# A change to a kernel

A Trainium2 kernel in raw Bass. Each change is traced through the code before it is run; then its result is given, and at the end why.

## The inputs

From the reference program:

~~~python
D_MODEL = 1024
BATCH = 1
SEQ = 256
DEPTH = 2
CHUNK = 64
N_META = 16
Q_BLOCK = 128
N_A = max(1, DEPTH // 2)
N_B = DEPTH - N_A
N_HEADS = 8
A_HEAD_DIM = D_MODEL // N_HEADS
A_KV_HEADS = 2
IDX_HEADS = 8
IDX_DIM = 64
TOPK_MAX = 256
A_Q = N_HEADS * A_HEAD_DIM
A_KV = A_KV_HEADS * A_HEAD_DIM
A_IDXQ = IDX_HEADS * IDX_DIM
A_SPLITS = [A_Q, A_Q + A_KV, A_Q + 2 * A_KV, A_Q + 2 * A_KV + A_IDXQ,
            A_Q + 2 * A_KV + A_IDXQ + IDX_DIM]
A_IN = A_Q + 2 * A_KV + A_IDXQ + IDX_DIM + IDX_HEADS
B_HEAD_DIM = D_MODEL // (2 * N_HEADS)
B_V_DIM = 2 * B_HEAD_DIM
B_Q = 2 * N_HEADS * B_HEAD_DIM
B_KV = 2 * N_HEADS * B_HEAD_DIM + N_HEADS * B_V_DIM
REL_BUCKETS = 32
REL_MAX_DIST = 128
D_FF = 2816
CONV_W = 3
EPS = 1e-6
NEG_INF = -1e30
FAR_CHUNK = 1 << 30
N_A_2 = DEPTH // 2
N_B_2 = DEPTH - N_A_2
GMLP_BLOCK = 128
GATE_DIM = 2 * D_MODEL
A_GROUPS = 8
A_GROUP_DIM = GATE_DIM // A_GROUPS
B_HEADS = 8
QK_NOPE = 128
QK_ROPE = 64
V_HEAD = 128
Q_LORA = 384
KV_LORA = 256
def setup_inputs(seed=0):
    out = dict(first_inputs(seed))
    for name, value in second_inputs(seed + 1).items():
        if name != "x":
            out[name + "_2"] = value
    return out
def setup_inputs(seed=0):
    import zlib
    import numpy as np
    out = dict(_drawn_inputs(seed))
    spreads = {}
    factors = {'qn_a': 3.452,
     'kn_a': 3.548,
     'lam_q1': 8.0,
     'conv_b': 4.437,
     'a_ln_v_g_2': 6.651,
     'a_ln_v_b_2': 8.0,
     'b_q_norm_g_2': 8.0,
     'kv_src_norm_g_2': 5.405,
     'kv_a_norm_g_2': 4.799}
    for name, (base, spread) in spreads.items():
        noise = np.random.default_rng([zlib.crc32(name.encode()), seed]).standard_normal(out[name].shape)
        drawn = base * np.exp(spread * noise) if base else spread * noise
        out[name] = __import__('jax').numpy.asarray(drawn.astype(out[name].dtype))
    for name, factor in factors.items():
        out[name] = (out[name] * factor).astype(out[name].dtype)
    return out
~~~

## The kernel

This version passes the check below. Parts that the changes do not touch are left out, as marked.

~~~python
import numpy as np
import concourse.bass as bass
from concourse import mybir
from contextlib import ExitStack
F32 = mybir.dt.float32
F32R = mybir.dt.float32r
I32 = mybir.dt.int32
ALU = mybir.AluOpType
ACT = mybir.ActivationFunctionType
AX = mybir.AxisListType
P = 128
D = 1024
DT = D // P
META = 16
T = META + 256
TOK = {"A": (META, META + P), "B": (META + P, T), "M": (0, META)}
TT = {"A": 0, "B": 1, "M": 2}
H = 8
# ... lines 19 to 31 left out
R = 4
# ... lines 33 to 38 left out
_at, VC = 0, {}
# ... lines 40 to 43 left out
    VC[_name] = _at
    _at += _n
NV = _at
C_ID, C_SWAP, C_INV, C_HS, C_SIGN = 0, 128, 256, 257, 259
NCONST = 260
# ... lines 49 to 66 left out
TILES_C = []
for _kind, _c in BLOCKS_C:
    TILES_C += [(_kind, _c, _half) for _half in range(2 if _kind in "nv" else 1)]
_n, _t = 0, 4
for _s in STAGES:
    _s.n0, _s.t0 = _n, _t
    _n += _s.blocks
    _t += _s.tiles
NBLOCKS = _n
_slot, ARRIVED = [0] * R, []
for _s in STAGES:
    for _j in range(_s.blocks):
        _slot[len(ARRIVED) % R] += 96 if _s.name == "cq" and BLOCKS_C[_j][0] == "r" else 32
        ARRIVED.append(_slot[len(ARRIVED) % R])
SPLITS = {"in": 0, "up0": 8, "kvb": 16, "qb": 24, "up1": 32, "gv": 40, "gu": 40, "mlp0": 48,
          "kva": 56, "qa": 64, "mlp1": 72}
NORM = {"in": 0, "up0": 1, "kvb": 2, "up1": 3, "gv": 4, "mlp0": 5, "kva": 6, "mlp1": 7, "out": 8}
CONV_IN, CONV_OUT = [0, META - (CONV - 1)], [0, META]
# ... lines 85 to 94 left out
for _p in range(1, 4):
    for _n, _o in enumerate((3, 5, 7, 9)):
        SUMS_B[12 * _p + _o] = [4 * _p + _n]
SQUARED_B = [j for j, (kind, _) in enumerate(TILES_B) if kind != "v"]
# ... lines 99 to 114 left out
def build(nc, x, meta, table, w_in_a, w_o_a, w_kv_b, w_q_b, w_o_b, w_up, w_down, a_w_in, a_w_s,
          a_b_s, a_w_out, b_w_q_a, b_w_q_b, b_w_o, kv_w_a, kv_w_b, mlp_w1, mlp_w2, positions,
          vecs, lams, consts, onehot, out):
    with ExitStack() as ctx:
        def sb(name, shape, dt=F32):
            return ctx.enter_context(nc.sbuf_tensor(name, shape, dt))
        def sem(name):
            return ctx.enter_context(nc.semaphore(name))
# ... lines 123 to 125 left out
        xh, xl = split_x[:, 0, :, :], split_x[:, 1, :, :]
        wide_h, wide_l = split_w[:, 0, :], split_w[:, 1, :]
        w_raw = sb("w_raw", [P, R, 1024])
        w_hi, w_lo = sb("w_hi", [P, R, 1024], F32R), sb("w_lo", [P, R, 1024], F32R)
# ... lines 130 to 133 left out
        vec = sb("vec", [P, NV])
        cst = sb("cst", [P, NCONST])
        ones = sb("ones", [P, P])
        neg_half = sb("neg_half", [P, 48])
        acc, sq_t = sb("acc", [P, T]), sb("sq_t", [P, T])
        rb = sb("rb", [P, T])
        small = sb("small", [P, 402])
        bank = [ctx.enter_context(nc.psum_tensor(f"bank{i}", [P, 512], F32)) for i in range(8)]
        stream, misc = bank[:4], bank[4:]
# ... lines 143 to 145 left out
        ident = cst[:, C_ID:C_ID + P]
        swap = cst[:, C_SWAP:C_SWAP + P]
        headcol = cst[:, C_HS:C_HS + 2]
        x_nat = skew[:, 0:3072].rearrange("p (t d) -> p t d", t=3)
# ... lines 150 to 164 left out
        def rcol(inst, tt, what=None):
# ... lines 166 to 173 left out
        S = {k: sem(k) for k in (
# ... lines 175 to 179 left out
        raw_loaded = [sem(f"raw_loaded{i}") for i in range(R)]
        steps = {"dve": 0, "pool": 0}
        def done(eng, ins, which):
            steps[which] += 1
            ins.then_inc(S[which + "_step"], 1)
            eng.wait_ge(S[which + "_step"], steps[which])
        def loads(name, i, j):
            def kt(w, k0, k1, c, n, c0=0, i_per=0):
                src = w[k0 * P:k1 * P, col(i, i_per, c, n)].rearrange("(k p) m -> p k m", p=P)
# ... lines 189 to 305 left out
        (wi_turned, idx_relu, rel_read, idx_sc, a_sq, a_ssq, v_turned, fk_ready, v_read, fk_spread,
# ... lines 307 to 310 left out
         idx_used, ob_sum, skew_masked) = [sem(k) for k in names]
        fq_ready, half_added = sem("fq_ready"), sem("half_added")
        meta_pair = sem("meta_pair")
        c_half, c_keys = sem("c_half"), sem("c_keys")
        kp_parted = sem("kp_parted")
        om_squared, om_summed, om_mean, om_fac, om_spread, om_copied, om_scaled, om_hi, om_lo = [
            sem(k) for k in ("om_squared om_summed om_mean om_fac om_spread om_copied om_scaled "
# ... lines 318 to 323 stand in the diff
        ffn = {k: sem(f"ffn_{k}") for k in ("cin", "ca", "cd", "silu", "gated", "hi", "lo")}
        mlp = {k: sem(f"mlp_{k}") for k in ("hi", "sq", "lo")}
        def fac(buf, r, tt):
            return buf[:, 3 * r + tt:3 * r + tt + 1]
        def facs(buf, r0, n, tt):
            return buf[:, 3 * r0 + tt:3 * (r0 + n - 1) + tt + 1:3]
        att_sems = [sem("att_" + k) for k in (
# ... lines 331 to 333 left out
        class Att:
            def __init__(self, name, maps, base, meta, fq):
                self.name, self.maps, self.base, self.meta, self.fq = name, maps, base, meta, fq
                self.ob = {"a": 0, "b": 8, "c": 8}[name]
                self.units = [(hh, qt) for qt in "AB" for hh in range(H)]
                if name == "b":
                    self.units = [(hh, qt) for hh in range(H) for qt in "AB"]
                if name == "c":
                    self.units = [(2 * i + e, qt) for i in range(4) for qt in "AB" for e in range(2)]
# ... lines 343 to 345 left out
            def keys(self, qt):
                lo = META if self.name == "c" else 0
                return lo, TOK[qt][1]
            def blocks(self, qt):
                own = {"A": ["A"], "B": ["A", "B"]}[qt]
                return own if self.name == "c" else own + ["M"]
        def half_heads(att, buf, r0, tt=None):
            v = buf[:, 0:24 * att.maps].rearrange("p (m x) -> p m x", m=att.maps)
# ... lines 354 to 362 left out
            eng.wait_ge(att.ol, att.ob + 8)
            if att.name == "a":
                eng.wait_ge(att.mo, att.meta + 1)
        SKEW_IN = 16 * P // SHIFTS
        INDEX = {6: [0, 1], 7: [2, 3, 4], 8: [5, 6, 7], 9: [8, 9], 10: [10, 11], 11: [12, 13],
# ... lines 368 to 374 stand in the diff
                return raw, lambda buf: buf[:, n % R, :]
# ... lines 376 to 381 stand in the diff
            return bk[:, P * (u % 2):P * (u % 2 + 1)]
        def lg_b(u):
            if u in (12, 14):
                return [stream[2][:, 144 * m:144 * (m + 1)] for m in range(2)]
            return LG_B
# ... lines 387 to 392 left out
        def bank_c(e):
            return stream[2 + e % 2]
        TURNED_C = misc[3]
        def tiles_before(e, keys):
            return sum((kind == "n") == keys for kind, _, _ in TILES_C[:e])
# ... lines 398 to 401 left out
        OUT_BANK = misc[0:3] + [stream[(ST["mlpd1"].t0 + 4) % R]]
        def out_columns(q, half):
            return vbuf[:, 1024 * q + 512 * half:1024 * q + 512 * (half + 1)]
        def unit_step(x):
            return divmod(x - UNIT0_B, 3) if x >= UNIT0_B else (-1, -1)
# ... lines 407 to 413 stand in the diff
        META_TP = {"a": stream[3], "b": SUM_B[:, 3 * P:4 * P]}
        META_OUT, META_SUM, META_FAC = SUM_B[:, 0:P], SUM_B[:, 3 * P:3 * P + 1], SUM_B[:, P:2 * P]
        bias_a = {"A": vbuf[:, 0:8 * 144].rearrange("p (h x) -> p h x", h=8),
                  "B": vbuf[:, 2944:2944 + 8 * T].rearrange("p (h x) -> p h x", h=8)}
        def sweep(eng, s, group, peel=None, straight=False):
# ... lines 419 to 424 left out
                    for g in range(4):
                        group(s, i, g)
            else:
                for g in range(s.groups):
                    group(s, None, g)
# ... lines 430 to 437 stand in the diff
                    sp.wait_ge(S["lo_ready"], at(i, per, n - R + 1))
                kind = BLOCKS_C[j][0] if s.name == "cq" else ""
                w = 512 if kind in ("n", "v") else WIDTH.get(s.name, P)
                slot = w_raw[:, n % R, :].rearrange("p (k m) -> p k m", m=w)
                for (k0, k1, c0, c1), src in loads(s.name, i, j):
                    dst = slot[:, k0:k1, c0:c1]
                    if kind in ("n", "v"):
                        dst = slot[:, k0, :].rearrange("p (h c) -> p h c", h=4)
                    if isinstance(src, list):
                        for k, one in enumerate(src):
                            sp.dma_start(slot[:, k0 + k, :].rearrange("p (h c) -> p h c", h=2), one)\
# ... lines 449 to 455 stand in the diff
                    sp.dma_start(lam_sb[0:64, :], lams).then_inc(S["lam_loaded"], 16)
            for s in STAGES:
                sweep(sp, s, lambda s, i, g: [load(s, i, 4 * s.bpg, g * s.bpg + b)
                                              for b in range(s.bpg)], peel=False)
            for half in range(2):
                for q in range(2):
                    sp.wait_ge(out_scaled if q else S["out_copied"], half + 1)
                    sp.dma_start(out[P * q:P * (q + 1), 512 * half:512 * (half + 1)],
                                 out_columns(q, half)).then_inc(S["out_stored"], 16)
            sp.wait_ge(S["out_stored"], 16 * 4)
        @block.tensor
        def _(pe):
            def step(s, i, g, b, body):
                j = g * s.bpg + b
                pe.wait_ge(S["lo_ready"], at(i, 4 * s.bpg, s.n0 + j + 1))
                body((s.n0 + j) % R).then_inc(S["block_done"], 1)
            def mm3(dst, lo, hi, mov_h, mov_l, first, last):
                pe.matmul(dst, lo, mov_h, start=first, stop=False)
                pe.matmul(dst, hi, mov_l, start=False, stop=False)
                return pe.matmul(dst, hi, mov_h, start=False, stop=last)
# ... lines 476 to 478 left out
            def bank_free(s, i, g, k=0):
                pe.wait_ge(S["tile_read"], at(i, 4 * s.tpg, s.t0 + g * s.tpg + k - R + 1))
            def product(s, i, g, mh, ml, t0, ready, nk, both=None, m=P):
                bank_free(s, i, g)
                dst = stream[(s.t0 + g) % R][0:m, 0:T - t0 if both is None else 512]
                for b in range(s.bpg):
                    k0 = 8 * b
                    k1 = min(k0 + 8, nk)
                    def body(slot):
                        for k in range(k0, k1):
                            if i is None:
                                ready(k)
                            w = slice((k - k0) * P, (k - k0) * P + m)
                            if both is None:
                                ins = mm3(dst, w_lo[:, slot, w], w_hi[:, slot, w], mh(k), ml(k),
                                          k == 0, k == nk - 1)
                            else:
                                ins = mm2(dst, w_lo[:, slot, w], w_hi[:, slot, w], mh(k),
                                          both(k), k == 0, k == nk - 1)
                        return ins
                    step(s, i, g, b, body)
            def from_x(s, t0=0):
                base = SPLITS[s.name]
                def ready(k):
                    pe.wait_ge(S["x_lo"], base + k + 1)
                both = (lambda k: split_x[:, :, k, t0:T]) if s.name in HALVES else None
                return dict(mh=lambda k: xh[:, k, t0:T], ml=lambda k: xl[:, k, t0:T], t0=t0,
                            ready=ready, nk=DT, both=both)
            def from_xb(s, t0=0):
                def ready(k):
                    pe.wait_ge(S["x_lo"], SPLITS[s.name] + k + 1)
# ... lines 510 to 525 left out
                tiles = "AB" if t0 else "ABM"
# ... lines 527 to 541 left out
            def head_squares(r0, slot, ssq_sem, sums=misc[2], every_row=False):
# ... lines 543 to 548 left out
            def logits(att, q_of, u):
# ... lines 550 to 559 left out
                if att.name == "a":
                    pe.wait_ge(keep_ready, TT[qt] + 1)
# ... lines 562 to 567 left out
            def turn_probs(att, v):
                hh, qt = att.units[v]
                bk = tp_bank(att, v)
                pe.wait_ge(att.p, att.base + v + 1)
                if att.name == "b":
                    bk = TP_B
# ... lines 574 to 630 left out
            def meta_turn(att):
                pe.wait_ge(att.mp, att.meta + 1)
                for hh in range(H):
                    ins = pe.transpose(META_TP[att.name][0:META, META * hh:META * (hh + 1)],
                                       lg_m[0:META, 0, hh, :], ident[0:META, 0:META])
                ins.then_inc(att.mt, 1)
            def meta_outputs(att, v_of):
# ... lines 638 to 640 left out
                for hh in range(0, H, n):
                    prob, val = pt_m[0:META, hh:hh + n, :], v_of(hh, "M")[0:META, :]
# ... lines 643 to 645 left out
            def meta_sums_b():
                pe.wait_ge(om_squared, 1)
                pe.matmul(META_SUM, meta_sq, ones[:, 0:1], start=True, stop=True)\
                    .then_inc(om_summed, 1)
            def meta_spread_b():
# ... lines 651 to 674 stand in the diff
                pe.matmul(misc[1][:, 64:66], ones[0:64, :], lam_prod[0:64, :],
                          start=True, stop=True).then_inc(S["lam_sums"], 1)
            s = ST["in"]
# ... lines 678 to 684 stand in the diff
                    rb_sums(0, 0)
                if g == 6:
                    pe.wait_ge(S["tile_read"], s.t0 + 6)
                    pe.wait_ge(S["rb_ready"], 1)
                    for q, tt in enumerate("AB"):
                        ins = pe.transpose(misc[3][:, 8 * q:8 * q + 8],
                                           wi[0:8, TOK[tt][0]:TOK[tt][1]], ident[0:8, 0:8])
                    ins.then_inc(wi_turned, 1)
                for n in INDEX.get(g, []):
                    lo, hi = TOK["AB"[n // 8]]
                    if n == 0:
                        pe.wait_ge(rel_read, 1)
                    elif n >= 8:
                        pe.wait_ge(idx_relu, n - 1)
                    elif n >= 3:
# ... lines 700 to 708 left out
                    pe.wait_ge(S["tile_read"], s.t0 + 10)
# ... lines 710 to 732 left out
                pe.wait_ge(S["tile_read"], ST["in"].t0 + 18)
# ... lines 734 to 737 left out
            def up(name, t0, first=None):
                s = ST[name]
                def two_tiles(src):
                    for g in range(2):
                        bank_free(s, None, g)
                    for k0, k1 in ((0, DT - 1), (DT - 1, DT)):
                        for g in range(2):
                            dst = stream[(s.t0 + g) % R][:, 0:512 if src["both"] else T - src["t0"]]
                            slot = (s.n0 + g) % R
                            pe.wait_ge(S["lo_ready"], s.n0 + g + 1)
# ... lines 748 to 758 left out
                            if k1 == DT:
                                ins.then_inc(S["block_done"], 1)
                    rb_sums(NORM[name], t0)
                def group(s, i, g):
                    src = from_x(s, t0 if first is None else first)
# ... lines 764 to 785 left out
                pe.wait_ge(S["tile_read"], s.t0 + j + 1)
# ... lines 787 to 808 left out
            def squares_sums(n):
# ... lines 810 to 818 left out
                c0 = 6 * c if kind == "k" else 48 + 6 * c
# ... lines 820 to 829 left out
                pe.wait_ge(S["tile_read"],
                           s.t0 + (23 if u == 12 else TILES_B.index(("q", hh // 2 + 4)) + 1))
# ... lines 832 to 837 left out
                pe.wait_ge(S["tile_read"], s.t0 + TILES_B.index(("q", p + 4)) + 1)
# ... lines 839 to 849 left out
                    pe.wait_ge(S["tile_read"], s.t0 + 24)
# ... lines 851 to 878 left out
            for j, (kind, c) in enumerate(TILES_B):
                pe.wait_ge(S["tile_read"], s.t0 + j - 1)
                pe.wait_ge(S["lo_ready"], s.n0 + j + 1)
                mh, ml = (xbh, xbl) if kind == "q" else (xh, xl)
                slot = (s.n0 + j) % R
                for k in range(DT):
                    if j == 0:
                        pe.wait_ge(S["x_lo"], SPLITS["kvb"] + k + 1)
                    if j == 3:
                        pe.wait_ge(S["x_lo"], SPLITS["qb"] + k + 1)
# ... lines 889 to 893 left out
                ins.then_inc(S["block_done"], 1)
# ... lines 895 to 902 left out
            pe.wait_ge(S["tile_read"], s.t0 + 24)
# ... lines 904 to 936 left out
            for g in range(3):
# ... lines 938 to 940 left out
                pe.wait_ge(S["lo_ready"], s.n0 + g + 1)
                heads_into(g, 0, 6)
            for g in range(3):
                heads_into(g, 6, 8).then_inc(S["block_done"], 1)
# ... lines 945 to 952 left out
            for g in range(4):
                for k in range(2):
                    bank_free(s, None, g, k)
                for b in range(4):
                    def body(slot):
                        w = w_hi[:, slot, :].rearrange("p (k m) -> p k m", k=2)
                        wl_ = w_lo[:, slot, :].rearrange("p (k m) -> p k m", k=2)
                        for kk in range(2):
                            k = 2 * b + kk
                            if g == 0:
                                pe.wait_ge(S["x_lo"], SPLITS["gv"] + k + 1)
# ... lines 964 to 998 left out
            pe.wait_ge(S["tile_read"], s.t0)
# ... lines 1000 to 1037 left out
                    pe.wait_ge(S["tile_read"], s.t0 - 1 + e)
# ... lines 1039 to 1041 left out
                    pe.wait_ge(S["tile_read"], s.t0 + tiles_before(e - 1, False))
            def block_c(b, halves=(0, 1)):
                kind, c = BLOCKS_C[b]
                slot = (s.n0 + b) % R
                pe.wait_ge(S["lo_ready"], s.n0 + b + 1)
                for half in halves if kind in "nv" else (0,):
                    e = TILES_C.index((kind, c, half))
                    free_c(e)
                    bk = bank_c(e)
# ... lines 1051 to 1070 left out
                    else:
                        ins.then_inc(S["block_done"], 1)
            def swap_c(c):
                pe.wait_ge(S["tile_read"], s.t0 + tiles_before(TILES_C.index(("r", c, 0)) + 1, False))
# ... lines 1075 to 1081 left out
                pe.wait_ge(S["tile_read"],
                           s.t0 + tiles_before(TILES_C.index(("q", hh // 2, 0)) + 1, False))
# ... lines 1084 to 1089 left out
                    pe.wait_ge(S["tile_read"], s.t0 + 2)
                if v == 8:
                    pe.wait_ge(S["tile_read"],
                               s.t0 + tiles_before(TILES_C.index(("v", 1, 1)) + 1, False))
# ... lines 1094 to 1110 left out
            def heads_into(g, k0, k1):
                slot = (wo.n0 + g) % R
# ... lines 1113 to 1117 left out
            def first_heads(g, k0, k1):
                pe.wait_ge(S["tile_read"], wo.t0)
                pe.wait_ge(att_c.ol, att_c.ob + (7 if g == 2 else 6 if k1 == 6 else 4))
                pe.wait_ge(S["lo_ready"], wo.n0 + g + 1)
# ... lines 1122 to 1150 left out
            for g in range(3):
                heads_into(g, 6, 8).then_inc(S["block_done"], 1)
# ... lines 1153 to 1188 left out
        def _(act):
            def prep(s, i, j):
# ... lines 1191 to 1193 left out
                act.wait_ge(raw_loaded[n % R], at(i, 32 * per // R, ARRIVED[n]))
                if i is not None or n >= R:
                    act.wait_ge(S["block_done"], at(i, per, n - R + 1))
                act.activation(w_hi[:, n % R, :], w_raw[:, n % R, :], ACT.Copy)\
                   .then_inc(S["hi_ready"], 1)
# ... lines 1199 to 1205 left out
                act.wait_ge(S["tile_read"], at(i, 4 * s.tpg, s.t0 + g * s.tpg + k + 1))
            def residual(s, i, g):
                name, off = GAIN[s.name]
                read(s, i, g)
                act.activation(seg(xh_flat, i, 4, g, T, 0, T), seg(h_flat, i, 4, g, T, 0, T),
                               ACT.Copy, scale=vcol(name, i, 4, off + g)).then_inc(S["x_hi"], 1)
# ... lines 1212 to 1214 left out
                    act.wait_ge(S["tile_read"], s.t0)
# ... lines 1216 to 1227 left out
            def turned(att, v):
# ... lines 1229 to 1232 left out
                act.activation(pt[:, v % 2, 0:nb, :], tp_bank(att, v)[:, 0:P * nb],
                               ACT.Copy).then_inc(att.pt, 1)
# ... lines 1235 to 1240 left out
            def meta_turned(att):
                act.wait_ge(att.mt, att.meta + 1)
                act.activation(pt_m[0:META, :, :],
                               META_TP[att.name][0:META, 0:P].rearrange("p (h t) -> p h t", h=8),
                               ACT.Copy).then_inc(att.mpt, 1)
            def attention(att, beside=None):
                n = len(att.units)
                own_meta = att.name != "c"
                for u in range(-2, n + 1):
# ... lines 1250 to 1259 left out
                    if u == 12 and own_meta:
                        act.wait_ge(att.mpv, att.meta + 1)
                        act.activation(aoh[:, :, 0:META],
                                       META_LG["a"][0][:, 0:P].rearrange("p (h t) -> p h t", h=8),
                                       ACT.Copy).then_inc(att.mo0, 1)
                    if u >= 2 and u % 2 == 0:
# ... lines 1266 to 1269 left out
                        act.activation(aoh[:, hh:hh + 2, lo:hi],
                                       PV_BANK[w % 2][:, 0:2 * P]
                                       .rearrange("p (h t) -> p h t", h=2),
                                       ACT.Copy).then_inc(att.oh, 1)
# ... lines 1274 to 1293 left out
            def value_b(h):
# ... lines 1295 to 1299 left out
                act.activation(vn_b[0:META, 2, P * h:P * (h + 1)], MB_B[0:META, 2 * P:3 * P],
                               ACT.Copy).then_inc(mb_read, 1)
# ... lines 1302 to 1305 left out
            def squares_b(n):
# ... lines 1307 to 1311 left out
                    act.wait_ge(S["tile_read"], ST["kvb"].t0 + j + 1)
                    act.activation(sq_b[n % 2], qk[:, 8 + c, :], ACT.Square).then_inc(b_sq, 1)
                    return
                act.wait_ge(S["block_done"], ST["kvb"].n0 + j + 1)
# ... lines 1316 to 1323 left out
                act.activation(sq_b[n % 2], stream[2 + j % 2][:, 0:T], ACT.Square).then_inc(b_sq, 1)
                act.wait_ge(b_sq, n + 1)
                act.sem_inc(S["tile_read"], 1)
# ... lines 1327 to 1342 left out
            def last_units_b():
# ... lines 1344 to 1366 left out
                act.activation(meta_fac, META_FAC, ACT.Copy).then_inc(om_copied, 1)
                act.wait_ge(om_scaled, 1)
                act.activation(aoh[:, :, 0:META], meta_out.rearrange("p (h t) -> p h t", h=8),
                               ACT.Copy).then_inc(om_hi, 1)
                square_b(15)
                high_b(6)
# ... lines 1373 to 1404 stand in the diff
                    tt = "ABM"[g - 1]
                    n = TOK[tt][1] - TOK[tt][0]
                    if g > 1:
                        act.wait_ge(x_squared, g - 1)
                    act.activation(scr[0:n, 1088:2112], x_nat[0:n, TT[tt], :], ACT.Square,
                                   accum_out=ms_all[0:n, TT[tt]:TT[tt] + 1]).then_inc(x_squared, 1)
                if g >= 6:
                    if g == 6:
                        act.wait_ge(S["tile_read"], s.t0 + 6)
                        act.wait_ge(x_squared, 3)
                    act.wait_ge(S["block_done"], s.n0 + g + 1)
                    bk = stream[(s.t0 + g) % R][:, 0:T]
                    if g not in (8, 9):
# ... lines 1418 to 1422 left out
                        act.activation(u_ring[:, k % 4, :], bk, ACT.Square).then_inc(a_sq, 1)
                    dst = (qk[:, 8 + g - 6, :] if g < 8 else vr_a[:, g - 8, :] if g < 10
                           else qk[:, g - 10, :])
                    act.activation(dst, bk, ACT.Copy).then_inc(S["tile_read"], 1)
                for n in INDEX.get(g, []):
# ... lines 1428 to 1447 left out
            def up(layer):
                c0 = CONV_OUT[layer]
# ... lines 1450 to 1485 left out
            def gv_after(s, i, g):
                act.wait_ge(S["block_done"], s.n0 + 4 * (g + 1))
# ... lines 1488 to 1491 left out
                                   scale=rcol(4, q)).then_inc(S["tile_read"], 1)
            stage("gv", gv_after)
            def high_product(c):
                act.wait_ge(gp_prod, c + 1)
                act.activation(wide_h[:, 256 * c:256 * (c + 1)], c_ring[:, c % 4, META:T],
                               ACT.Copy).then_inc(gp_hi, 1)
# ... lines 1498 to 1539 left out
            def evict_c(kind, c, half=0):
                bk = bank_c(TILES_C.index((kind, c, half)))
                if kind == "v" and half == 0:
                    act.wait_ge(c_half, 2 * c + 2)
                else:
                    act.wait_ge(S["block_done"], s.n0 + BLOCKS_C.index((kind, c)) + 1)
# ... lines 1546 to 1552 left out
                ins.then_inc(S["tile_read"], 1)
# ... lines 1554 to 1556 left out
            act.wait_ge(S["tile_read"], s.t0)
# ... lines 1558 to 1604 left out
        def _(pool):
# ... lines 1606 to 1616 left out
                    pool.wait_ge(S["tile_read"], base + m + 1)
# ... lines 1618 to 1628 left out
            def up(layer):
                c0 = CONV_OUT[layer]
                def gate(s, i, g):
# ... lines 1632 to 1642 left out
                    pool.tensor_copy(high, gated).then_inc(ffn["hi"], 1)
                    pool.wait_ge(ffn["hi"], at(i, 2, pair + 1))
                    pool.tensor_tensor(seg(wide_l, i, 2, p, T, c0, T), gated, high.bitcast(F32),
                                       ALU.subtract).then_inc(ffn["lo"], 1)
                sweep(pool, ST[f"up{layer}"], gate)
            def hidden(layer):
                def square(s, i, g):
                    n = F2T * layer + g
                    pool.wait_ge(S["tile_read"], at(i, 4, s.t0 + g + 1))
# ... lines 1652 to 1656 left out
                    pool.tensor_tensor(seg(wide_l, i, 4, g, 256, 0, 256), c_ring[:, g, META:T], hi,
                                       ALU.subtract).then_inc(mlp["lo"], 1)
                sweep(pool, ST[f"mlp{layer}"], square)
            def query_factors(first, tiles):
                def part(buf):
# ... lines 1662 to 1670 left out
            def masked_bias(qt, half):
# ... lines 1672 to 1675 left out
                pool.wait_ge(roots_ready, 1 if half == 0 else 2 if qt == "A" else 3)
                pool.wait_ge(S["skew_loaded"], SKEW_IN)
                pool.wait_ge(skew_masked, 1)
                pool.tensor_tensor(dst, sk[:, 4 * half:4 * half + 4, o:o + hi],
                                   g.to_broadcast([P, 4, hi]), ALU.mult).then_inc(bias_ready, 1)
# ... lines 1681 to 1764 left out
        def _(dve):
            halves_before = [0]
            def prep(s, i, j):
# ... lines 1768 to 1770 left out
                dve.wait_ge(S["hi_ready"], at(i, per, n + 1))
                dve.tensor_tensor(w_lo[:, n % R, :], w_raw[:, n % R, :],
                                  w_hi[:, n % R, :].bitcast(F32), ALU.subtract)\
                   .then_inc(S["lo_ready"], 1)
# ... lines 1775 to 1786 left out
            def made(s, i, g):
                dve.wait_ge(S["block_done"], at(i, 4 * s.bpg, s.n0 + (g + 1) * s.bpg))
# ... lines 1789 to 1811 left out
            def residual_stage(name, t0, straight=False, beside={}):
# ... lines 1813 to 1820 left out
                       .then_inc(S["tile_read"], 1)
                def low(s, i, g):
# ... lines 1823 to 1828 left out
                    dve.scalar_tensor_tensor(seg(xl_flat, i, 4, g, T, 0, T),
# ... lines 1830 to 1832 left out
                                             ALU.mult, ALU.subtract).then_inc(S["x_lo"], 1)
# ... lines 1834 to 1857 left out
            def second(s, g):
                name, off, by, base = SECOND[s.name]
                for c in by.get(g, []):
                    dve.wait_ge(S["x_hi"], base + c + 1)
                    dve.scalar_tensor_tensor(xbl[:, c, :], h[:, c, :],
                                             vcol(name, None, 0, off + c),
                                             xbh[:, c, :].bitcast(F32),
                                             ALU.mult, ALU.subtract).then_inc(S["x_lo"], 1)
# ... lines 1866 to 1922 left out
            meta_shape = [META, H, META]
            def meta_scores(att):
# ... lines 1925 to 1937 left out
                src = lg0[0:META, :].rearrange("p (h t) -> p h t", h=n)
                dve.tensor_tensor(both, src, f, ALU.mult).then_inc(att.mread, 1)
# ... lines 1940 to 1945 left out
                dve.tensor_tensor(both, both, top.unsqueeze(2).to_broadcast(both_shape),
                                  ALU.subtract).then_inc(att.ml, 1)
            def meta_probs(att):
# ... lines 1949 to 1951 left out
                both = sq_t[0:META, 0:n * META].rearrange("p (h t) -> p h t", h=n)
# ... lines 1953 to 1959 left out
                ins = dve.tensor_tensor(both, both, sums.unsqueeze(2).to_broadcast(both_shape), ALU.mult)
# ... lines 1961 to 1965 left out
            dve.memset(ones[:, :], 1.0)
            dve.memset(vn_a[:, 2, :], 0.0)
            dve.memset(ms_all[:, 0:3], 1.0)
            dve.memset(osq, 0.0)
            dve.memset(fq_a, 1.0)
# ... lines 1971 to 1989 stand in the diff
                dve.tensor_scalar(rel_sb[0:8, :], misc[0][0:8, 0:RELS], -1.0, None, ALU.mult)\
                   .then_inc(rel_read, 1)
                dve.wait_ge(S["lam_exp"], 1)
                done(dve, dve.tensor_tensor(lam_neg, lam_e[:, 1:2], lam_e[:, 0:1], ALU.subtract),
                     "dve")
# ... lines 1995 to 2002 left out
            def topk():
                for q in range(2):
                    hi = TOK["AB"[q]][1]
# ... lines 2006 to 2010 left out
                    for _ in range(TOPK // 8):
# ... lines 2012 to 2026 left out
            def query_sums(att, half):
                for tt in "ABM":
                    n = TOK[tt][1] - TOK[tt][0]
                    f = half_heads(att, fq_a, 4 * half, TT[tt])[0:n]
                    ins = dve.tensor_scalar(f, half_heads(att, misc[2 + half], 4 * half, TT[tt])[0:n],
                                            e_scaled[0:n, TT[tt]:TT[tt] + 1], None, ALU.add)
                    if half == 1 or tt == "M":
# ... lines 2034 to 2039 left out
            def first_mean_squares():
                dve.wait_ge(x_squared, 3)
                ms = ms_all[:, 0:3]
                dve.tensor_scalar(ms, ms, 1.0 / D, EPS, ALU.mult, ALU.add)\
                   .then_inc(S["mean_sq"], 1)
                own("mean_sq", 1)
                done(dve, dve.tensor_scalar(em_all[:, 0:3], ms, EPS, None, ALU.mult), "dve")
            def in_after(s, i, g):
                if g == 4:
                    first_mean_squares()
# ... lines 2050 to 2056 stand in the diff
                if g < 6:
                    made(s, i, g)
                    bk = out_of(s, g)
                    if g == 0:
                        dst, src = ki, bk[:, 0:T]
                    elif g < 5:
                        dst, src = qi[:, g - 1, :], bk[:, 0:T]
                    else:
                        dst, src = wi[0:8, :], bk[0:8, 0:T]
                    dve.tensor_copy(dst, src).then_inc(S["tile_read"], 1)
                if g == 1:
                    tables()
                if g == 3:
                    dve.tensor_copy(ident_r, ident)
# ... lines 2071 to 2077 left out
                for n in INDEX.get(g, []):
# ... lines 2079 to 2137 left out
            def score_a(hh, qt, banks, dst, negated_top, lo, hi):
                dve.wait_ge(bias_ready, {("A", 0): 1, ("B", 0): 2, ("A", 1): 3, ("B", 1): 4}[qt, hh // 4])
# ... lines 2140 to 2145 left out
            def up(layer):
                u0, c0 = CONV_IN[layer], CONV_OUT[layer]
# ... lines 2148 to 2154 left out
                       .then_inc(S["tile_read"], 1)
# ... lines 2156 to 2184 left out
            def tile_b(j):
                kind, c = TILES_B[j]
                dve.wait_ge(S["block_done"], s_b.n0 + j + 1)
                bk = stream[2 + j % 2][:, 0:T]
                if j >= 1 and TILES_B[j - 1][0] == "q" and kind != "q":
                    dve.wait_ge(S["tile_read"], s_b.t0 + j)
# ... lines 2191 to 2205 left out
                ins.then_inc(S["tile_read"], 1)
# ... lines 2207 to 2222 left out
            def output_low(h):
                dve.wait_ge(ob_hi, h + 1)
                dve.scalar_tensor_tensor(aol[:, h, META:T], MB_B[:, 0:2 * P], gsub,
                                         aoh[:, h, META:T].bitcast(F32),
                                         ALU.mult, ALU.subtract).then_inc(mb_read, 1)
# ... lines 2228 to 2254 left out
            def last_units_b():
# ... lines 2256 to 2276 left out
                dve.tensor_tensor(aol[:, :, 0:META], meta_out.rearrange("p (h t) -> p h t", h=8),
                                  aoh[:, :, 0:META].bitcast(F32), ALU.subtract).then_inc(om_lo, 1)
# ... lines 2279 to 2304 left out
                dve.wait_ge(S["tile_read"], s.t0 + 2 * (g + 1))
# ... lines 2306 to 2349 left out
                                  ALU.mult).then_inc(S["tile_read"], 1)
# ... lines 2351 to 2356 left out
            def angles():
                turn = 2 * np.pi
                c1 = 6.28125
# ... lines 2360 to 2388 left out
                       .then_inc(S["tile_read"], 1)
# ... lines 2390 to 2398 left out
            def kva_after(s, i, g):
# ... lines 2400 to 2405 left out
                bk = out_of(s, g)[:, 0:256]
                if g < 2:
                    dve.tensor_copy(c_raw[:, g, :], bk).then_inc(S["tile_read"], 1)
# ... lines 2409 to 2411 left out
                    dve.sem_inc(S["tile_read"], 1)
# ... lines 2413 to 2427 left out
                   .then_inc(S["tile_read"], 1)
# ... lines 2429 to 2447 left out
            def keys_c(c, half):
# ... lines 2449 to 2451 left out
                else:
                    dve.wait_ge(S["block_done"], s_c.n0 + BLOCKS_C.index(("n", c)) + 1)
                bk = bank_c(TILES_C.index(("n", c, half)))
# ... lines 2455 to 2513 left out
            dve.wait_ge(S["tile_read"], ST["mlpd1"].t0 + 8)
# ... lines 2515 to 2548 left out
def kernel(**inputs):
# ... lines 2550 to 2562 left out
    vecs = np.concatenate([_columns(v) for v in parts.values()], axis=1)
    lams = np.stack([a[k].reshape(-1) for k in ("lam_q1", "lam_q2", "lam_k1", "lam_k2")], axis=1)
    consts, onehot = _constants()
    arrays = {k: (a[k][0] if k in _DROP else a[k]) for k in _INS}
    arrays.update(vecs=vecs, lams=lams, consts=consts, onehot=onehot)
# ... lines 2568 to 2581 left out
~~~

## The check

Each version is built for the chip and then run in the instruction-level simulator with its race detector on. The run must end, and the outputs must be finite and agree with the reference within bounds. A version can fail by a data race, a semaphore race, a deadlock, NaN or inf, wrong values, a read of memory that it has not written, or a refusal by the build. The simulator fills memory that was never written with NaN and refuses most reads of bytes that still belong to an earlier tile. The race detector takes semaphore waits and drains, with what follows from them, as order. Queue order serves between TensorE's matmuls and transposes, except in the row-tile case below; on another engine it does not order a compute instruction's write after an earlier compute instruction's read, whatever the distance. It also counts as data races, when nothing orders them, two engines on one PSUM bank and 32-partition quadrant, reads included; two matmuls from different row tiles of one tiling mode into one bank and quadrant; and two Pool instructions in which different Q7 cores both read or both write the same 16 partitions, the cores being counted from each operand's start partition. A wait on an engine's compute instruction covers its earlier compute instructions. Most reads of SBUF or PSUM bytes last written under another tensor's name are refused, padding included.

## Change 1, to the kernel above

~~~diff
--- before.py
+++ after.py
@@ -318,6 +318,7 @@
                              "om_hi om_lo").split()]
         x_kept, x_squared = sem("x_kept"), sem("x_squared")
         last_squared, out_scaled = sem("last_squared"), sem("out_scaled")
+        x_meta_turned, first_high, first_low = sem("x_meta_turned"), sem("first_high"), sem("first_low")
         x_loaded = {tt: sem(f"x_loaded_{tt}") for tt in "ABM"}
         late_params = sem("late_params")
         keep_ready, bias_ready, fq_negated, roots_ready = [sem(k) for k in "keep_ready bias_ready fq_negated roots_ready".split()]
@@ -368,7 +369,7 @@
                  12: [14, 15]}
         def INDEX_BANK(n):
             return misc[n % 3] if n < 8 else misc[n % 2]
-        FIRST_BLOCKS = {1: [0], 6: [1], 7: [2]}
+        FIRST_HALF = {0: 0, 3: 1}
         def first_raw(n):
             raw = w_raw[:, n % R, :]
             if n > 0:
@@ -376,6 +377,10 @@
             raw = raw.rearrange("p (k m) -> p k m", k=8)[:, :, 0:64].unsqueeze(2)
             return (raw.to_broadcast([P, 8, 2, 64]),
                     lambda buf: buf[:, 0, :].rearrange("p (k e m) -> p k e m", k=8, e=2))
+        def first_half(part):
+            raw, slot = first_raw(0)
+            k = slice(4 * part, 4 * part + 4)
+            return raw[:, k], lambda buf: slot(buf)[:, k]
         LG_B, TP_B, MB_B, SUM_B = stream[0:2], misc[2], misc[0], misc[3]
         def pv_b(u):
             bk = stream[3] if u in (12, 13) else misc[1]
@@ -407,7 +412,13 @@
         def pair_columns(buf, p, c0=0):
             return buf[:, c0:c0 + 48].rearrange("p (m x) -> p m x", m=2)[:, :, 6 * p:6 * p + 6]
         LG_BANK = [[misc[0], misc[1]], [stream[2], stream[3]]]
-        X_BANK = stream + misc
+        X_PAIR = stream[1:4] + misc[0:1]
+        def x_turned_bank(c):
+            return X_PAIR[c // 2][:, 256 * (c % 2):256 * (c % 2 + 1)]
+        def x_turned_pair(p):
+            return X_PAIR[p][:, :].rearrange("p (n t) -> p n t", n=2)
+        x_turned_meta = misc[1][:, 0:DT * META].rearrange("p (n t) -> p n t", n=DT)
+        x_meta = sq_t[:, 0:DT * META].rearrange("p (n t) -> p n t", n=DT)
         TP_BANK = [misc[2], misc[3]]
         PV_BANK = [stream[0], stream[1]]
         META_LG = {"a": [misc[1]], "b": [SUM_B[:, P:2 * P], SUM_B[:, 2 * P:3 * P]]}
@@ -430,8 +441,11 @@
         block = ctx.enter_context(nc.Block())
         @block.sync
         def _(sp):
-            sp.dma_start(x_nat[:, 0, :], x[0:P, :]).then_inc(x_loaded["A"], 16)
-            sp.dma_start(x_nat[:, 1, :], x[P:2 * P, :]).then_inc(x_loaded["B"], 16)
+            def load_tokens(c0, c1):
+                for q, tt in enumerate("AB"):
+                    sp.dma_start(x_nat[:, q, c0:c1], x[P * q:P * (q + 1), c0:c1])\
+                      .then_inc(x_loaded[tt], 16)
+            load_tokens(0, D // 2)
             def load(s, i, per, j):
                 n = s.n0 + j
                 if i is not None or n >= R:
@@ -449,7 +463,10 @@
                               .then_inc(raw_loaded[n % R], 16)
                     else:
                         sp.dma_start(dst, src).then_inc(raw_loaded[n % R], 16)
+                if s.name == "in" and j == 0:
+                    load_tokens(D // 2, D)
                 if s.name == "in" and j == 2:
+                    sp.dma_start(cst[:, P:NCONST], consts[:, P:NCONST]).then_inc(late_params, 16)
                     sp.dma_start(vec[:, 16:NV], vecs[:, 16:NV]).then_inc(late_params, 16)
                     sp.dma_start(onehot_sb[0:32, :], onehot).then_inc(S["table_loaded"], 16)
                     sp.dma_start(table_sb[0:32, :], table).then_inc(S["table_loaded"], 16)
@@ -651,24 +668,50 @@
                 pe.wait_ge(om_fac, 1)
                 pe.matmul(META_FAC, meta_col[:, 1:2].to_broadcast([P, P]), ident,
                           start=True, stop=True).then_inc(om_spread, 1)
+            def warm_up(n):
+                for _ in range(n):
+                    pe.matmul(stream[0][:, 0:P], ones[:, :], ones[:, :], start=True, stop=True)
+            def turn_x(tt, c):
+                q = TT[tt]
+                ins = pe.transpose(x_turned_bank(c)[:, P * q:P * (q + 1)],
+                                   x_nat[:, q, c * P:(c + 1) * P], ident)
+                if tt == "B":
+                    ins.then_inc(S["x_turned"], 1)
+            pe.wait_ge(S["setup_dve"], 1)
+            warm_up(7)
             pe.wait_ge(S["consts_loaded"], 16)
             for bk in TP_BANK:
                 pe.transpose(bk[:, 2 * P:3 * P], ident, ident)
-            pe.wait_ge(S["setup_dve"], 1)
-            for c0 in range(0, DT, 4):
-                for tt in "MAB":
-                    lo, hi = TOK[tt]
-                    if c0 == 0:
-                        pe.wait_ge(x_loaded[tt], 16)
-                    for c in range(c0, c0 + 4):
-                        ins = pe.transpose(X_BANK[c][:, lo:hi],
-                                           x_nat[0:hi - lo, TT[tt], c * P:(c + 1) * P],
-                                           ident[0:hi - lo, 0:hi - lo])
-                        if tt == "B":
-                            ins.then_inc(S["x_turned"], 1)
+            pe.wait_ge(x_loaded["A"], 16)
+            for c in range(4):
+                turn_x("A", c)
+            pe.wait_ge(x_loaded["M"], 16)
+            for c in range(DT):
+                ins = pe.transpose(x_turned_meta[:, c, :], x_nat[0:META, 2, c * P:(c + 1) * P],
+                                   ident[0:META, 0:META])
+            ins.then_inc(x_meta_turned, 1)
+            pe.wait_ge(x_loaded["B"], 16)
+            for c in range(4):
+                turn_x("B", c)
+            warm_up(2)
+            pe.wait_ge(x_loaded["A"], 32)
+            for c in range(4, DT):
+                turn_x("A", c)
+            def first_product():
+                for k in range(DT):
+                    pe.wait_ge(*((first_low, 1) if k < 4 else (S["lo_ready"], 1)))
+                    pe.wait_ge(S["x_lo"], k + 1)
+                    w = slice(k * P, (k + 1) * P)
+                    ins = mm3(stream[0][:, 0:T], w_lo[:, 0, w], w_hi[:, 0, w], xh[:, k, :],
+                              xl[:, k, :], k == 0, k == DT - 1)
+                    if k in (0, 1):
+                        pe.wait_ge(x_loaded["B"], 32)
+                        turn_x("B", 4 + 2 * k)
+                        turn_x("B", 5 + 2 * k)
+                ins.then_inc(S["block_done"], 1)
             def tables():
                 pe.wait_ge(S["table_loaded"], 32)
-                pe.wait_ge(x_kept, 4)
+                pe.wait_ge(x_kept, 1)
                 pe.matmul(misc[0][0:8, 0:RELS], table_sb[0:32, :], onehot_sb[0:32, :],
                           start=True, stop=True).then_inc(S["rel_sums"], 1)
                 pe.wait_ge(S["lam_prod"], 1)
@@ -678,7 +721,10 @@
             qk_a = lambda hh, m: [(qk[:, hh, :], qk[:, 8 + hh // 4, :])]
             v_a = lambda hh, bl: vn_a[:, TT[bl], P * (hh // 4):P * (hh // 4 + 1)]
             for g in range(18):
-                product(s, None, g, m=8 if g == 5 else P, **from_x(s))
+                if g == 0:
+                    first_product()
+                else:
+                    product(s, None, g, m=8 if g == 5 else P, **from_x(s))
                 if g == 1:
                     tables()
                 if g == 5:
@@ -1373,32 +1419,38 @@
                 prep(ST["kvb"], None, 24)
                 scaled_b(7)
                 high_b(7)
-            act.dma_start(cst[:, :], consts).then_inc(S["consts_loaded"], 16)
+            act.dma_start(cst[:, 0:P], consts[:, 0:P]).then_inc(S["consts_loaded"], 16)
+            act.dma_start(vec[:, 0:16], vecs[:, 0:16]).then_inc(S["params_loaded"], 16)
             act.dma_start(x_nat[0:META, 2, :], meta).then_inc(x_loaded["M"], 16)
-            act.dma_start(vec[:, 0:16], vecs[:, 0:16]).then_inc(S["params_loaded"], 16)
             act.wait_ge(S["setup_dve"], 1)
             act.activation(nm[:, 0:1], ones[:, 0:1], ACT.Copy)
             act.wait_ge(S["params_loaded"], 16)
+            def first_block(n):
+                raw, slot = first_raw(n)
+                act.wait_ge(raw_loaded[n % R], ARRIVED[n])
+                act.activation(slot(w_hi), raw, ACT.Copy).then_inc(S["hi_ready"], 1)
             for c in range(DT):
                 act.wait_ge(S["x_turned"], c + 1)
-                act.activation(xh[:, c, :], X_BANK[c][:, 0:T], ACT.Copy,
+                act.activation(xh[:, c, META:T], x_turned_bank(c), ACT.Copy,
                                scale=vcol("ln_attn_g", None, 0, c)).then_inc(S["x_hi"], 1)
-                for n in FIRST_BLOCKS.get(c, []):
-                    raw, slot = first_raw(n)
-                    act.wait_ge(raw_loaded[n % R], ARRIVED[n])
-                    act.activation(slot(w_hi), raw, ACT.Copy).then_inc(S["hi_ready"], 1)
-                    if n == 1:
-                        act.wait_ge(S["tile_read"], 1)
-                        for kept in (1, 2, 3):
-                            act.wait_ge(S["x_lo"], kept + 1)
-                            act.activation(h[:, kept, :], X_BANK[kept][:, 0:T], ACT.Copy)\
-                               .then_inc(S["tile_read"], 1)
-            for c in range(4, DT):
-                act.wait_ge(S["x_lo"], c + 1)
-                act.activation(h[:, c, :], X_BANK[c][:, 0:T], ACT.Copy).then_inc(x_kept, 1)
+                if c in FIRST_HALF:
+                    part = FIRST_HALF[c]
+                    raw, slot = first_half(part)
+                    act.wait_ge(raw_loaded[0], 16 * (part + 1))
+                    act.activation(slot(w_hi), raw, ACT.Copy)\
+                       .then_inc(S["hi_ready"] if part else first_high, 1)
+            first_block(1)
+            act.wait_ge(S["x_lo"], 1)
+            act.activation(h[:, :, 0:META], x_turned_meta, ACT.Copy).then_inc(S["tile_read"], 1)
+            for p in range(4):
+                act.wait_ge(S["x_lo"], 2 * p + 2)
+                act.activation(h[:, 2 * p:2 * p + 2, META:T], x_turned_pair(p), ACT.Copy)\
+                   .then_inc(S["tile_read"] if p < 3 else x_kept, 1)
+                if p == 1:
+                    first_block(2)
             def in_after(s, i, g):
                 if g == 1:
-                    act.wait_ge(late_params, 16)
+                    act.wait_ge(late_params, 32)
                     act.wait_ge(S["lam_sums"], 1)
                     act.activation(lam_e, misc[1][:, 64:66], ACT.Exp).then_inc(S["lam_exp"], 1)
                 if 1 <= g <= 3:
@@ -1971,19 +2023,31 @@
             dve.memset(neg_half[:, :], -0.5).then_inc(S["setup_dve"], 1)
             own("setup_dve", 1)
             dve.wait_ge(S["params_loaded"], 16)
+            meta_shape = [P, DT, META]
+            dve.wait_ge(x_meta_turned, 1)
+            gains = vec[:, VC["ln_attn_g"]:VC["ln_attn_g"] + DT].unsqueeze(2).to_broadcast(meta_shape)
+            done(dve, dve.tensor_tensor(x_meta, x_turned_meta, gains, ALU.mult), "dve")
+            done(dve, dve.tensor_copy(xh[:, :, 0:META], x_meta), "dve")
+            dve.tensor_tensor(xl[:, :, 0:META], x_meta, xh[:, :, 0:META].bitcast(F32), ALU.subtract)
+            def first_block(n):
+                raw, slot = first_raw(n)
+                dve.wait_ge(S["hi_ready"], n + 1)
+                dve.tensor_tensor(slot(w_lo), raw, slot(w_hi).bitcast(F32), ALU.subtract)\
+                   .then_inc(S["lo_ready"], 1)
             for c in range(DT):
                 dve.wait_ge(S["x_hi"], c + 1)
-                dve.scalar_tensor_tensor(xl[:, c, :], X_BANK[c][:, 0:T],
+                dve.scalar_tensor_tensor(xl[:, c, META:T], x_turned_bank(c),
                                          vcol("ln_attn_g", None, 0, c),
-                                         xh[:, c, :].bitcast(F32), ALU.mult, ALU.subtract)\
+                                         xh[:, c, META:T].bitcast(F32), ALU.mult, ALU.subtract)\
                    .then_inc(S["x_lo"], 1)
-                if c == 0:
-                    dve.tensor_copy(h[:, 0, :], X_BANK[0][:, 0:T]).then_inc(S["tile_read"], 1)
-                for n in FIRST_BLOCKS.get(c, []):
-                    raw, slot = first_raw(n)
-                    dve.wait_ge(S["hi_ready"], n + 1)
+                if c in FIRST_HALF:
+                    part = FIRST_HALF[c]
+                    raw, slot = first_half(part)
+                    dve.wait_ge(S["hi_ready"] if part else first_high, 1)
                     dve.tensor_tensor(slot(w_lo), raw, slot(w_hi).bitcast(F32), ALU.subtract)\
-                       .then_inc(S["lo_ready"], 1)
+                       .then_inc(S["lo_ready"] if part else first_low, 1)
+            first_block(1)
+            first_block(2)
             lam_init = 0.8 - 0.6 * float(np.exp(-0.3))
             def tables():
                 dve.wait_ge(S["rel_sums"], 1)
@@ -2050,7 +2114,7 @@
                 if g == 6:
                     norm_row(0, 0)
                 if g == 0:
-                    dve.wait_ge(late_params, 16)
+                    dve.wait_ge(late_params, 32)
                     dve.wait_ge(S["lam_loaded"], 16)
                     dve.tensor_tensor(lam_prod[0:64, :], lam_sb[0:64, 0:2], lam_sb[0:64, 2:4],
                                       ALU.mult).then_inc(S["lam_prod"], 1)
~~~

### Trace

1. The hunks in order.
   - Semaphores `x_meta_turned`, `first_high`, `first_low` are added.
   - `FIRST_BLOCKS` becomes `FIRST_HALF = {0: 0, 3: 1}`; `first_half` slices block 0 by k.
   - `X_BANK`, one bank per c, becomes `X_PAIR`, two c per bank: `stream[1:4]` and `misc[0]`. The meta columns go to `misc[1]`, and `x_meta` to `sq_t`.
   - SP loads tokens in two column halves, both on `x_loaded[tt]`.
   - SP loads the rest of `cst` on `late_params`.
   - PE gets `warm_up`, `turn_x` and `first_product`; `tables` waits `x_kept` 1.
   - ACT splits the `cst` load and rewrites the x and h loops.
   - DVE adds meta splitting and rewrites its x loop.
   - DVE waits `late_params` 32.

2. Tile counts. Formerly `tile_read` received one increment from DVE and three from ACT, and `_t` starts at 4. Now ACT gives one for the meta copy and three for p = 0, 1, 2, again 4, and p = 3 gives `x_kept`. `bank_free` for g=1 needs 4+1-4+1 = 2, which follows the p=0 copy of `stream[1]`. g=2 needs 3 (`stream[2]`, p=1) and g=3 needs 4 (`stream[3]`, p=2). `stream[0]` held only warm-up results. These counts hold.

3. `tables()` writes `misc[0]` and `misc[1]` after `x_kept` 1. That increment is on the p=3 copy, the last reader of `misc[0]`, and the meta copy of `misc[1]` comes earlier on ACT. Its wait on `x_lo` 1 puts it after DVE's meta reads. Closed.

4. Deadlock? PE's k=0 needs `first_low` and `x_lo` 1. ACT gives `x_hi` 1 from `x_turned` 1 and `first_high` from `raw_loaded[0]` 16; DVE follows. After k=0 PE turns B for c=4,5, after k=1 for c=6,7. k=2 and k=3 need `x_lo` 3 and 4, whose transposes preceded the product. k=4 needs `lo_ready` 1, made by ACT and DVE at c=3, which needs only `raw_loaded[0]` 32. ACT's c=4 needs `x_turned` 5, issued after k=0. DVE's `first_block(2)` needs `hi_ready` 3, which ACT gives after p=1 at `x_lo` 4. No cycle.

5. Meta columns. DVE writes `x_meta`, 128 columns of `sq_t` (T = 272), with `done` between dependent steps. `xh[:, :, 0:META]` and `xl[:, :, 0:META]` are written before DVE's c=0 increment of `x_lo`, so PE's `x_lo` wait covers them. The tensor inputs are one PSUM operand and one SBUF operand, a legal form. `ones` is written before `setup_dve`, on which `warm_up` waits. No unwritten read is seen here.

6. Which bank does each c use? c=0 is `stream[1]` columns 0:256 and c=1 is columns 256:512 of the same bank. c=2,3 share `stream[2]`, c=4,5 `stream[3]`, c=6,7 `misc[0]`. PE issues `for c in range(4): turn_x("B", c)`, and each call does `ins.then_inc(S["x_turned"], 1)`. ACT at c=0 waits `act.wait_ge(S["x_turned"], c + 1)`, so 1, then reads `x_turned_bank(0)` over all 128 partitions. PE's next instruction, `turn_x("B", 1)`, writes `stream[1]` columns 384:512.
   Is there any wait between them? PE has none on `x_hi` or `x_lo` inside that loop, and ACT needs only 1. Nothing orders them. The Trainium skill's PSUM page says that engines collide by bank and 32-partition quadrant, disjoint columns included, and that hardware does not arbitrate. This is a bank conflict.

7. The same question for the two readers. After ACT's c=2, `x_hi` is 3 and DVE's `scalar_tensor_tensor` reads `stream[2]`. ACT goes straight to c=3, waiting only `x_turned` 4, and reads `stream[2]` too. No `x_lo` wait precedes ACT's c=3 read, so this is a second unordered pair, read against read. With the former one bank per c, ACT's next read was in another bank. Last trip: c=6 by DVE and c=7 by ACT share `misc[0]` likewise, and PE's B transpose of c=7 can meet ACT's read of c=6. The h copies are safe from this, since p waits `x_lo` 2p+2.

8. DMA prefixes. `load_tokens(0, D // 2)` and `load_tokens(D // 2, D)` both add 16 to `x_loaded["A"]`, and SP does not wait between them. PE waits 16 before turning c=0..3. The Trainium skill's DMA page says that completion is not FIFO per issuing engine and that a prefix wait on one semaphore with two DMAs in flight may pass early. So 16 can be met by a mix of increments, and the same holds for `raw_loaded[0]` at 16 when block 0 arrives in two DMAs. The lines splitting block 0 in `loads` are left out. This is a second fault, ambiguous in kind: a semaphore race by its wait, a data race by its read of `x_nat`. Whether the detector treats one SP queue's DMAs as ordered is not printed.

9. Late constants. Columns P to NCONST arrive under `late_params`, and ACT and DVE wait for the total of 32, two DMAs. That is a full count, so it closes for those waits. Other readers of `swap` and `headcol` lie in lines left out.

10. Weighing. Step 6 holds on every schedule by the printed waits: PE's B transpose of c=1 against ACT's read of c=0 in `stream[1]`, and step 7 adds ACT against DVE. Step 8 is earlier in program order, but depends on how the detector orders DMAs on one queue. The forecast is a data race on a PSUM bank, with a semaphore race on `x_loaded` as the alternative.

Verdict before the run: it fails with a data race (chance of passing: 6 in 100).

### Result

The version failed with a semaphore race.

~~~text
SemaphoreRace: PE (I-1670) waits for semaphore $213 x_loaded_A >= 16, which can be met by SP (I-52) (incremented it to 16) and also by SP (I-56) (incremented it to 32): on hardware the wait may pass after either.
~~~

## Trying a fix

Step 8 found this: `x_loaded_A` ($213) takes SP's I-52 to 16 and I-56 to 32 unordered, so PE's wait for 16 (I-1670) may mix halves. SP must order the halves, likewise block 0's on `raw_loaded[0]`. Steps 6 and 7 need waits on whole pairs and on `x_lo`.

~~~diff
--- before.py
+++ after.py
@@ -444,4 +444,6 @@
             def load_tokens(c0, c1):
                 for q, tt in enumerate("AB"):
+                    if c0 > 0:
+                        sp.wait_ge(x_loaded[tt], 16)
                     sp.dma_start(x_nat[:, q, c0:c1], x[P * q:P * (q + 1), c0:c1])\
                       .then_inc(x_loaded[tt], 16)
@@ -455,4 +457,6 @@
                 slot = w_raw[:, n % R, :].rearrange("p (k m) -> p k m", m=w)
                 for (k0, k1, c0, c1), src in loads(s.name, i, j):
+                    if s.name == "in" and j == 0 and k0 > 0:
+                        sp.wait_ge(raw_loaded[0], 16)
                     dst = slot[:, k0:k1, c0:c1]
                     if kind in ("n", "v"):
@@ -1431,5 +1435,7 @@
                 act.activation(slot(w_hi), raw, ACT.Copy).then_inc(S["hi_ready"], 1)
             for c in range(DT):
-                act.wait_ge(S["x_turned"], c + 1)
+                act.wait_ge(S["x_turned"], 2 * (c // 2) + 2)
+                if c % 2:
+                    act.wait_ge(S["x_lo"], c)
                 act.activation(xh[:, c, META:T], x_turned_bank(c), ACT.Copy,
                                scale=vcol("ln_attn_g", None, 0, c)).then_inc(S["x_hi"], 1)
@@ -2115,4 +2121,5 @@
                     norm_row(0, 0)
                 if g == 0:
+                    dve.wait_ge(x_kept, 1)
                     dve.wait_ge(late_params, 32)
                     dve.wait_ge(S["lam_loaded"], 16)
~~~

Each second increment now follows SP's wait for the first 16. ACT reads a bank only after both B transposes, and an odd c only after DVE's read of the even one; k=0 and k=1 still supply counts 6 and 8. The `x_kept` wait keeps DVE's first `tile_read` increment behind ACT's four. No semaphore is added. The risks are block 0's left-out split, likely by k, and left-out readers of late constants. Chance of passing: 72 in 100.

The patched version read memory that it had not written, or went out of bounds.

~~~text
RuntimeError: Attempt to read data for psum tensor bank6 (id: 7) accessed memory that's partially uninitialized
~~~

### A second try, on top of the first

The `x_loaded_A` message is gone and a fault it hid shows: a read of bank6, which is `misc[2]`, meets unwritten bytes. The old `X_BANK = stream + misc` filled columns 0:272 of every bank over 128 partitions. `X_PAIR` stops at `misc[0]`, so of the start-up transposes only those of the `TP_BANK` loop write `misc[2]` and `misc[3]`, in columns 256:384. ACT's `turned` reads `tp_bank(att, v)[:, 0:P * nb]`; for query tile A of attention a the blocks are A and M, so M lies in columns 128:256, where its transpose likely writes only 16 partitions. Other left-out readers may also rest on the old fill. PE can fill 0:384 of both banks. `misc[1]` has the same gap from column 128, so it is filled too, ahead of the meta transposes.

~~~diff
--- before.py
+++ after.py
@@ -685,6 +685,7 @@
             warm_up(7)
             pe.wait_ge(S["consts_loaded"], 16)
-            for bk in TP_BANK:
-                pe.transpose(bk[:, 2 * P:3 * P], ident, ident)
+            for bk in misc[1:4]:
+                for c in range(3):
+                    pe.transpose(bk[:, P * c:P * (c + 1)], ident, ident)
             pe.wait_ge(x_loaded["A"], 16)
             for c in range(4):
~~~

Columns 0:384 of `misc[1]`, `misc[2]` and `misc[3]` now hold finite values on all partitions, which covers what the old transposes and the `TP_BANK` loop wrote. The writes come before any reader and are TensorE instructions in queue order. `ident` is already waited for through `consts_loaded`. The remaining risk is a race in left-out lines, such as a reader of `swap` or `headcol`, that this stop kept from showing. Chance of passing: 77 in 100.

The patched version passed the check.

The runs confirm the order on `x_loaded` and that filling the banks ended the unwritten read. The halves are cured, with more order than needed: SP stalls before each second part, giving up overlap of the halves, where separate semaphores would do. The column place of M and the `k0` split are guesses at left-out lines. In bank6 the fill only puts finite bytes where the old transposes had put some: the message does not name the reader of bank6, and whether any result uses those bytes is not printed. The pair, `x_lo` and `x_kept` waits and the fill of `misc[1]` were tested by no run alone; the patched version was not run on a chip.

## Why change 1 failed

The check decides the first fault: a wait that different unordered increments can meet is a semaphore race. A later increment is safe when ordered after the wait, or after the increments that the wait counted. Before the change each token tile came in one DMA, so 16 was its full count.

The second fault rests on the check's rule against reading memory the version has not written. The full-width x transposes into every bank had met that rule until the change.

A chip could be harmed by the first fault too. The Trainium skill's DMA page says that a DMA's engines finish independently, and that with two DMAs in flight on one semaphore the later one's early engine completions can fill the count. PE could then transpose stale `x_nat` bytes.

The trace in hindsight. Step 8 found the reported fault with its mechanism, but step 10 ranked it second. Step 8's doubt, "Whether the detector treats one SP queue's DMAs as ordered is not printed", was left to decide the ranking. The check's list names a semaphore race beside the data race, and the same step had quoted that completion is not FIFO per issuing engine. Calling the fault ambiguous in kind was also loose.

Steps 6 and 7 remain sound by the code: adjacent c shared a bank, with no wait between the accesses that those steps name. No run reported that conflict, and the patched version closes it with waits.

Step 8's other case, `raw_loaded[0]` at 16, was mended beside it; no run reported it.

The trace missed the fault of the second run. Step 1 listed the move away from `X_BANK`, but step 5's "No unwritten read is seen here" looked at the new meta columns and not at the banks that the x transposes no longer fill.

Step 2's "These counts hold" was also more than it had shown. It counted ACT's four increments of `tile_read` and did not ask whether DVE's own first one, at g=0, comes after them. DVE's `first_block(2)` puts that increment after ACT's copy of p=1, but no printed wait of change 1 puts it after the copy of p=2, so by the printed lines it could be the fourth. The first try's `x_kept` wait orders it; whether the left-out lines already did is not shown, and no run reported it.

To carry over. When a load is split so that a consumer can start on the first part, check that each part has its own semaphore, or that the second part's increment is ordered after the wait or after the first part's full count: a wait for 16 of an eventual 32, with neither order present, is a semaphore race. When writes move to other banks, check which later reads relied on the old ones having filled theirs.
